# SWA half of the mix transpose moved from TensorE and PSUM bank 6 to a VectorE block transpose with GpSimd quadrant copies

A Trainium2 kernel in raw Bass, reviewed for correctness before it was run.

## The reference

~~~python
import jax, jax.numpy as jnp
from jax import lax
import numpy as np
D_MODEL = 1024
BATCH = 1
SEQ = 256
DEPTH = 2
HEAD_DIM = 64
MOBA_HEADS = 8
SWA_HEADS = 8
SWA_KV_HEADS = 2
MOBA_WIDTH = MOBA_HEADS * HEAD_DIM
SWA_WIDTH = SWA_HEADS * HEAD_DIM
SWA_KV_WIDTH = SWA_KV_HEADS * HEAD_DIM
MIX_WIDTH = MOBA_WIDTH + SWA_WIDTH
IN_WIDTH = 3 * MOBA_WIDTH + SWA_WIDTH + 2 * SWA_KV_WIDTH
MOBA_BLOCK = 256
MOBA_TOPK = 3
MOBA_Q_CHUNK = 32
SWA_WINDOW = 128
D_FF = -(-8 * D_MODEL // (3 * 256)) * 256
ROPE_THETA = 10000.0
EPS = 1e-6
NEG_INF = -1e30
SPLIT_OFFSETS = [MOBA_WIDTH, 2 * MOBA_WIDTH, 3 * MOBA_WIDTH,
                 3 * MOBA_WIDTH + SWA_WIDTH, 3 * MOBA_WIDTH + SWA_WIDTH + SWA_KV_WIDTH]
kernel_name = "hymba_moba_swa_sink_sandwich_trunk"
def rms_norm(x, g):
    xf = x.astype(jnp.float32)
    y = xf * lax.rsqrt(jnp.mean(xf * xf, axis=-1, keepdims=True) + EPS)
    return (y * g.astype(jnp.float32)).astype(x.dtype)
def rope_tables(seq):
    inv = 1.0 / (ROPE_THETA ** (jnp.arange(0, HEAD_DIM, 2, dtype=jnp.float32) / HEAD_DIM))
    ang = jnp.arange(seq, dtype=jnp.float32)[:, None] * inv[None, :]
    return jnp.cos(ang), jnp.sin(ang)
def apply_rope(x, cos, sin):
    x1, x2 = jnp.split(x.astype(jnp.float32), 2, axis=-1)
    c = cos[None, :, None, :]
    s = sin[None, :, None, :]
    return jnp.concatenate([x1 * c - x2 * s, x2 * c + x1 * s], axis=-1).astype(x.dtype)
def moba_attention(q, k, v):
    b, s, h, d = q.shape
    nb = -(-s // MOBA_BLOCK)
    pad = nb * MOBA_BLOCK - s
    scale = d ** -0.5
    qh = jnp.transpose(q, (0, 2, 1, 3))
    def to_blocks(a):
        a = jnp.pad(jnp.transpose(a, (0, 2, 1, 3)), ((0, 0), (0, 0), (0, pad), (0, 0)))
        return a.reshape(b, h, nb, MOBA_BLOCK, d)
    kb, vb = to_blocks(k), to_blocks(v)
    k_mean = jnp.mean(kb.astype(jnp.float32), axis=3)
    q_blk = jnp.arange(s) // MOBA_BLOCK
    gate = jnp.einsum('bhtd,bhnd->bhtn', qh.astype(jnp.float32), k_mean)
    fully_past = jnp.arange(nb)[None, :] < q_blk[:, None]
    gate = jnp.where(fully_past, gate, -jnp.inf)
    n_sel = min(MOBA_TOPK, nb)
    _, sel = lax.top_k(gate, n_sel)
    nc = s // MOBA_Q_CHUNK
    def to_chunks(a):
        a = a.reshape(a.shape[:2] + (nc, MOBA_Q_CHUNK) + a.shape[3:])
        return jnp.moveaxis(a, 2, 0)
    bi = jnp.arange(b)[:, None, None, None]
    hi = jnp.arange(h)[None, :, None, None]
    def chunk_fn(args):
        qc, selc, ci = args
        t = ci * MOBA_Q_CHUNK + jnp.arange(MOBA_Q_CHUNK)
        blk = t[0] // MOBA_BLOCK
        ks = kb[bi, hi, selc]
        vs = vb[bi, hi, selc]
        valid = jnp.arange(n_sel) < blk
        lp = jnp.einsum('bhcd,bhcjkd->bhcjk', qc, ks,
                        preferred_element_type=jnp.float32) * scale
        lp = jnp.where(valid[None, None, None, :, None], lp, NEG_INF)
        lp = lp.reshape(b, h, MOBA_Q_CHUNK, n_sel * MOBA_BLOCK)
        k_own = lax.dynamic_index_in_dim(kb, blk, axis=2, keepdims=False)
        v_own = lax.dynamic_index_in_dim(vb, blk, axis=2, keepdims=False)
        lo = jnp.einsum('bhcd,bhkd->bhck', qc, k_own,
                        preferred_element_type=jnp.float32) * scale
        kpos = blk * MOBA_BLOCK + jnp.arange(MOBA_BLOCK)
        lo = jnp.where(kpos[None, :] <= t[:, None], lo, NEG_INF)
        p = jax.nn.softmax(jnp.concatenate([lp, lo], axis=-1), axis=-1)
        pp = p[..., :n_sel * MOBA_BLOCK].reshape(b, h, MOBA_Q_CHUNK, n_sel, MOBA_BLOCK)
        po = p[..., n_sel * MOBA_BLOCK:]
        return (jnp.einsum('bhcjk,bhcjkd->bhcd', pp.astype(v.dtype), vs)
                + jnp.einsum('bhck,bhkd->bhcd', po.astype(v.dtype), v_own))
    o = lax.map(chunk_fn, (to_chunks(qh), to_chunks(sel), jnp.arange(nc)))
    o = jnp.moveaxis(o, 0, 2).reshape(b, h, s, d)
    return jnp.transpose(o, (0, 2, 1, 3))
def swa_sink_attention(q, k, v, sinks):
    b, s, hq, d = q.shape
    hkv = k.shape[2]
    g = hq // hkv
    w = SWA_WINDOW
    nblk = s // w
    scale = d ** -0.5
    qb = q.reshape(b, nblk, w, hkv, g, d)
    def band(a):
        ab = a.reshape(b, nblk, w, hkv, d)
        prev = jnp.pad(ab, ((0, 0), (1, 0), (0, 0), (0, 0), (0, 0)))[:, :-1]
        return jnp.concatenate([prev, ab], axis=2)
    kb, vb = band(k), band(v)
    logits = jnp.einsum('bnqhgd,bnphd->bhgnqp', qb, kb,
                        preferred_element_type=jnp.float32) * scale
    qpos = jnp.arange(nblk)[:, None, None] * w + jnp.arange(w)[None, :, None]
    kpos = jnp.arange(nblk)[:, None, None] * w - w + jnp.arange(2 * w)[None, None, :]
    diff = qpos - kpos
    mask = (diff >= 0) & (diff < w) & (kpos >= 0)
    logits = jnp.where(mask, logits, NEG_INF)
    sink = jnp.broadcast_to(sinks.astype(jnp.float32).reshape(hkv, g)[None, :, :, None, None, None],
                            logits.shape[:-1] + (1,))
    p = jax.nn.softmax(jnp.concatenate([logits, sink], axis=-1), axis=-1)[..., :-1]
    o = jnp.einsum('bhgnqp,bnphd->bnqhgd', p.astype(v.dtype), vb)
    return o.reshape(b, s, hq, d)
def hybrid_layer(x, cos, sin, w_in, b_in, w_out, g_attn_pre, g_attn_post, g_moba_out,
                 g_swa_out, sinks, g_ffn_pre, g_ffn_post, w_gate, w_up, w_down):
    b, s, _ = x.shape
    h = rms_norm(x, g_attn_pre)
    proj = jnp.einsum('bsd,de->bse', h, w_in) + b_in
    mq, mk, mv, sq, sk, sv = jnp.split(proj, SPLIT_OFFSETS, axis=-1)
    mq = apply_rope(mq.reshape(b, s, MOBA_HEADS, HEAD_DIM), cos, sin)
    mk = apply_rope(mk.reshape(b, s, MOBA_HEADS, HEAD_DIM), cos, sin)
    mv = mv.reshape(b, s, MOBA_HEADS, HEAD_DIM)
    sq = apply_rope(sq.reshape(b, s, SWA_HEADS, HEAD_DIM), cos, sin)
    sk = apply_rope(sk.reshape(b, s, SWA_KV_HEADS, HEAD_DIM), cos, sin)
    sv = sv.reshape(b, s, SWA_KV_HEADS, HEAD_DIM)
    mo = rms_norm(moba_attention(mq, mk, mv).reshape(b, s, MOBA_WIDTH), g_moba_out)
    so = rms_norm(swa_sink_attention(sq, sk, sv, sinks).reshape(b, s, SWA_WIDTH), g_swa_out)
    mix = jnp.concatenate([mo, so], axis=-1)
    x = x + rms_norm(jnp.einsum('bse,ed->bsd', mix, w_out), g_attn_post)
    h = rms_norm(x, g_ffn_pre)
    f = jax.nn.silu(jnp.einsum('bsd,df->bsf', h, w_gate)) * jnp.einsum('bsd,df->bsf', h, w_up)
    x = x + rms_norm(jnp.einsum('bsf,fd->bsd', f, w_down), g_ffn_post)
    return x
def setup_inputs(seed: int = 0) -> dict:
    key = jax.random.key(seed)
    ks = jax.random.split(key, 16)
    f32 = jnp.float32
    def nrm(k, shape, scale):
        return jax.random.normal(k, shape, f32) * scale
    def gain(k, width):
        return 1.0 + 0.05 * jax.random.normal(k, (DEPTH, width), f32)
    return {
        "x": jax.random.normal(ks[0], (BATCH, SEQ, D_MODEL), f32),
        "w_in": nrm(ks[1], (DEPTH, D_MODEL, IN_WIDTH), D_MODEL ** -0.5),
        "b_in": nrm(ks[2], (DEPTH, IN_WIDTH), 0.02),
        "w_out": nrm(ks[3], (DEPTH, MIX_WIDTH, D_MODEL), MIX_WIDTH ** -0.5),
        "g_attn_pre": gain(ks[4], D_MODEL),
        "g_attn_post": gain(ks[5], D_MODEL),
        "g_moba_out": gain(ks[6], MOBA_WIDTH),
        "g_swa_out": gain(ks[7], SWA_WIDTH),
        "attn_sinks": nrm(ks[8], (DEPTH, SWA_HEADS), 0.5),
        "g_ffn_pre": gain(ks[9], D_MODEL),
        "g_ffn_post": gain(ks[10], D_MODEL),
        "w_gate": nrm(ks[11], (DEPTH, D_MODEL, D_FF), D_MODEL ** -0.5),
        "w_up": nrm(ks[12], (DEPTH, D_MODEL, D_FF), D_MODEL ** -0.5),
        "w_down": nrm(ks[13], (DEPTH, D_FF, D_MODEL), D_FF ** -0.5),
    }
def reference(x, w_in, b_in, w_out, g_attn_pre, g_attn_post, g_moba_out, g_swa_out,
              attn_sinks, g_ffn_pre, g_ffn_post, w_gate, w_up, w_down):
    cos, sin = rope_tables(x.shape[1])
    for i in range(DEPTH):
        x = hybrid_layer(x, cos, sin, w_in[i], b_in[i], w_out[i], g_attn_pre[i], g_attn_post[i],
                         g_moba_out[i], g_swa_out[i], attn_sinks[i], g_ffn_pre[i], g_ffn_post[i],
                         w_gate[i], w_up[i], w_down[i])
    return x
_drawn_inputs = setup_inputs
def setup_inputs(seed=0):
    import zlib
    import numpy as np
    out = dict(_drawn_inputs(seed))
    spreads = {}
    factors = {'attn_sinks': 3.348}
    for name, (base, spread) in spreads.items():
        noise = np.random.default_rng([zlib.crc32(name.encode()), seed]).standard_normal(out[name].shape)
        drawn = base * np.exp(spread * noise) if base else spread * noise
        out[name] = __import__('jax').numpy.asarray(drawn.astype(out[name].dtype))
    for name, factor in factors.items():
        out[name] = (out[name] * factor).astype(out[name].dtype)
    return out
~~~

## The kernel before

This version passed the check below.

Parts that the change does not touch are left out, as marked.

~~~python
from contextlib import ExitStack
import concourse.bass as bass
from concourse import mybir
F32 = mybir.dt.float32
F32R = mybir.dt.float32r
BF16 = mybir.dt.bfloat16
ACT = mybir.ActivationFunctionType
ALU = mybir.AluOpType
AX = mybir.AxisListType
P = 128
D = 1024
T = 2
SEQ = P * T
HEAD = 64
HEADS = 8
GROUP = HEADS * HEAD
KV = 2 * HEAD
IN = 4 * GROUP + 2 * KV
FF = 2816
BANK = 512
SCALE = HEAD ** -0.5
EPS = 1e-6
NEG = -1e30
MOBA, SWA = 0, 1
BLOCK = 2048
BLOCKS = [("in", 0, 8, 3 * GROUP + GROUP, 256)]
for col in (3 * GROUP, GROUP, 0, 2 * GROUP):
    BLOCKS += [("in", k, 4, col, BANK) for k in (0, 4)]
FIRST_OUT = len(BLOCKS)
BLOCKS += [("out", k, 4, col, BANK) for k in (4, 0) for col in (0, BANK)]
FIRST_FFN = len(BLOCKS)
FFN_CHUNKS = -(-FF // BANK)
for c in range(FF // BANK):
    BLOCKS += [(m, k, 4, c * BANK, BANK) for m in ("gate", "up") for k in (0, 4)]
LAST = FFN_CHUNKS - 1
LAST_COLS = FF - LAST * BANK
BLOCKS += [("both", k, 4, LAST * BANK, BANK) for k in (0, 4)]
FIRST_DOWN = len(BLOCKS)
KF = FF // P
FAST = 3
FAST_CHUNKS = 2
RAW_AT = []
# ... lines 43 to 47 left out
FIRST_LATE = len(BLOCKS)
BLOCKS += [("down", k, 2, 0, D) for k in (14, 16, 18, 20)]
NB = len(BLOCKS)
LOADED = [b for b in range(NB) if BLOCKS[b][0] != "sum"]
NL = len(LOADED)
PROJ_COLS = [(4 * GROUP, 256), (3 * GROUP, BANK), (GROUP, BANK), (0, BANK), (2 * GROUP, BANK)]
EARLY = {0: ((0, 2), (2, 4), (4, 6), (6, 8)), 1: ((0, 2), (2, 4))}
RAW = 3
SLOTS = 4
SUMS = 2
# ... lines 58 to 79 left out
ROUNDS = [(0, (0, 1, 2, 3)), (1, (0, 1)), (1, (2, 3))]
class Order:
    def __init__(self, names):
# ... lines 83 to 85 left out
        self.said = 0
    def tick(self, name):
        assert self.names[self.said % self.n] == name, (self.names[self.said % self.n], name)
        self.said += 1
# ... lines 90 to 93 left out
HOLDS = [[] for _ in range(8)]
# ... lines 95 to 106 left out
        if c < LAST:
            HOLDS[3 - 2 * t].append(("up", c, t))
for c in range(2):
    HOLDS[2 + c].append(("down", 0, c))
    HOLDS[c].append(("down", 1, c))
for j in range(2):
    HOLDS[4 + j].append(("ht", 0, j, 1))
    for g in (SWA, MOBA):
        for r in range(3 if g == SWA else 2):
            HOLDS[4 + j] += [("scores", g, r, j), ("pt", g, r, j)]
    HOLDS[4 + j].append(("ht", 1, j, 1))
HOLDS[6] += [("ht", 0, 0, 0), ("qk", 0, 0), ("qk", 1, 0), ("qk", 0, 1), ("qk", 1, 1), ("qk", 2, 0), ("qk", 2, 1),
             ("qk", 3, 0), ("qk", 3, 1), ("mix", SWA, 0), ("mix", SWA, 1), ("mix", MOBA, 0), ("mix", MOBA, 1),
             ("ht", 1, 0, 0)]
HOLDS[7] += [("ht", 0, 1, 0), ("proj", 0, 1), ("pv", SWA, 0), ("pv", SWA, 1), ("pv", MOBA, 0), ("pv", MOBA, 1), ("ht", 1, 1, 0)]
BANK_OF = {name: b for b in range(8) for name in HOLDS[b]}
def trunk(nc, x_in, b_in, g_attn_pre, g_attn_post, g_moba, g_swa, sinks_in,
          g_ffn_pre, g_ffn_post, w_blocks, rope_in, first_lead_in, first_rest_in, second_in, out):
    depth = b_in.shape[0]
    with ExitStack() as ctx:
        def sb(name, shape, dt=F32):
            return ctx.enter_context(nc.sbuf_tensor(name, shape, dt))
        def sem(name):
            return ctx.enter_context(nc.semaphore(name))
        x = sb("x", [P, T, D])
        actT = {s: sb("actT_" + s, [P, D // P, SEQ], F32R) for s in "hl"}
        fT = {s: sb("fT_" + s, [P, 33, P], F32R) for s in "hl"}
        raw = sb("raw", [P, RAW, BLOCK])
        w = {s: sb("w_" + s, [P, SLOTS, BLOCK], F32R) for s in "hl"}
        gains = sb("gains", [P, 2 * D])
        gain_a = gains[:, 0:D]
        gain_ffn = gains[:, D:2 * D]
        bias = gain_ffn.rearrange("p (a n) -> p a n", a=2)
        gain_b = sb("gain_b", [P, D])
        work = sb("work", [P, 11, BANK])
        stage = work[:, 0, :]
        roped = {(ci, t): work[:, 1 + (T * ci + t - T) % 3, :] for ci in range(1, 4) for t in range(T)}
        probs, probsT = ({(g, r): work[:, (at - 4 if (g, r) == (MOBA, 2) else at):][:, 0:2, :]
                          for g in (SWA, MOBA) for r in range(3)} for at in (4, 6))
# ... lines 146 to 150 left out
        LEAD = D // P
# ... lines 152 to 155 left out
              for t in range(T)]
        still = work[:, 9, :].bitcast(BF16)
        silu = [work[:, 2 + t, :] for t in range(T)]
        f = [work[:, 8 + t, :] for t in range(T)]
        squares = [work[:, 6 + t, :] for t in range(T)]
        crossed = [work[:, 4 + t, :] for t in range(T)]
        with ExitStack() as mixers:
            def mixer_sb(name, shape):
                return mixers.enter_context(nc.sbuf_tensor(name, shape, F32))
            v = {MOBA: mixer_sb("v_moba", [P, T, GROUP]), SWA: mixer_sb("v_swa", [P, T, KV])}
            qT = {g: mixer_sb(f"qT_{g}", [P, 4, SEQ]) for g in (MOBA, SWA)}
            kT = {MOBA: mixer_sb("kT_0", [P, 4, SEQ]), SWA: mixer_sb("kT_1", [P, 1, SEQ])}
        fX = {s: sb("fX_" + s, [P, 18, P], F32R) for s in "hl"}
        sums = [gains[:].rearrange("p (a n) -> p a n", a=2), work_row[:, 0:4 * BANK].rearrange("p (a n) -> p a n", a=2)]
        m1_sum = rope_tmp
        u4, u2, u3, u7 = (work[:, q, :] for q in (0, 2, 3, 2))
        ident = sb("ident", [P, P])
        masks = sb("masks", [P, 4, P], BF16)
        rope = sb("rope", [P, 2, T, HEAD // 2])
        cos, sin = rope[:, 0], rope[:, 1]
        sinks = sb("sinks", [P, 2, 4])
        neg_max = sb("neg_max", [P, 2, T, 2, 4])
        row_sum = sb("row_sum", [P, 2, T, 2, 4])
        neg_sinks = sb("neg_sinks", [P, 2, 4])
        sink_exp = sb("sink_exp", [P, 2, 4])
        norms = sb("norms", [P, 16])
# ... lines 182 to 187 left out
        bank = [ctx.enter_context(nc.psum_tensor(f"bank{b}", [P, BANK], F32)) for b in range(8)]
# ... lines 189 to 217 left out
        rstd_x_ready = sem("rstd_x_ready")
        squares_y = sem("squares_y")
        rstd_y_ready = sem("rstd_y_ready")
        rotated = sem("rotated")
        max_ready = sem("max_ready")
        sink_arg_ready = sem("sink_arg_ready")
        neg_sinks_ready = sem("neg_sinks_ready")
        sink_exp_ready = sem("sink_exp_ready")
        probsT_used = sem("probsT_used")
        o_ready = sem("o_ready")
        rstd_o_ready = sem("rstd_o_ready")
        o_scaled = sem("o_scaled")
        eps_added = sem("eps_added")
        last_eps_ready = sem("last_eps_ready")
        last_sum_ready = sem("last_sum_ready")
        half_ready = sem("half_ready")
        squares_ready = [sem(f"squares_ready{t}") for t in range(T)]
        crossed_in = sem("crossed_in")
        f_hi_ready = sem("f_hi_ready")
        last_silu_ready = sem("last_silu_ready")
        f_lo_ready = sem("f_lo_ready")
        s_added = sem("s_added")
        s_hi_ready = sem("s_hi_ready")
        s_lo_ready = sem("s_lo_ready")
        sums_ready = sem("sums_ready")
# ... lines 243 to 248 left out
        HELD = [Order(names) for names in HOLDS]
        USED = Order([b for b in range(NB) if not completes(b, T - 1)])
        tiles = [(ph, t) for ph in range(2) for t in range(T)]
        X_READY, ROWS, SQ_X, R_X, R_Y = (Order(tiles) for _ in range(5))
        SQ_Y = Order([(ph, t, c) for ph, t in tiles for c in range(2)])
        groups = [(SWA, 0), (SWA, 1), (MOBA, 0), (MOBA, 1)]
        O_READY, R_O, O_SCALED = (Order(groups) for _ in range(3))
# ... lines 256 to 259 left out
        rounds = [(g, r) for g in (SWA, MOBA) for r in range(3)]
        MAX = Order([(g, r, j) for g, r in rounds for j in range(2)])
        PV = Order([(g, r, j) for g, r in rounds for j in range(2) if r == 1 or j == 0])
        SINK_ARG, SINK_EXP = Order([0, 1]), Order([0, 1])
        HIT = Order([("ht", 0, 0, 0), ("ht", 0, 0, 1), ("ht", 0, 1, 0), ("ht", 0, 1, 1), ("mix", SWA, 0),
                     ("mix", SWA, 1), ("mix", MOBA, 0), ("mix", MOBA, 1), ("ht", 1, 0, 0), ("ht", 1, 0, 1),
                     ("ht", 1, 1, 0), ("ht", 1, 1, 1)])
        F_PARTS = Order([(c, t) for c in range(FFN_CHUNKS) for t in range(T)])
        def transposed(name):
            if name[0] == "ht":
                return actT, 4 * name[3], 4, name[2]
            return actT, 4 * name[1], 4, name[2]
        def f_blocks(c):
            return min(4, KF - 4 * c)
        def f_count(L, c):
            return L * FFN_CHUNKS + c + 1
        def f_view(c, t):
            return crossed[t][:, 0:f_blocks(c) * P].rearrange("p (i k b) -> p k i b", i=4, b=32)
        def f_odd(c, t, u):
            return crossed[t].rearrange("p (i k u b) -> p u k i b", i=4, u=2, b=32)[:, u]
        def fast_pairs(c):
            return min(2, FAST - 2 * c)
        def f_tiles(s, c, t):
            if c == 0:
                return fT[s][:, 4 * t:4 + 2 * t, :]
# ... lines 285 to 305 left out
        def early_cols(b, p):
            n = BLOCKS[b][4]
            return slice(EARLY[b][p][0] * n, EARLY[b][p][1] * n)
        def tokens(t):
            return slice(t * P, (t + 1) * P)
        def broadcast(row, width):
# ... lines 312 to 314 left out
        def _(sp):
# ... lines 316 to 385 left out
            for c in range(2):
                sp.wait_ge(half_ready, c + 1)
                cols = slice(c * BANK, (c + 1) * BANK)
                sp.dma_start(out[0, tokens(1), cols], x[:, 1, cols]).then_inc(out_done, 16)
            sp.wait_ge(out_done, 16 * 3)
        @block.gpsimd
        def _(pool):
# ... lines 393 to 396 left out
            for t in range(T):
# ... lines 398 to 405 left out
                pool.sem_inc(rows_ready, 1)
            nc.gpsimd.memset(ident[:], 0.0).then_inc(const_ready, 1)
            nc.gpsimd.memset(masks[:], 0.0).then_inc(const_ready, 1)
            nc.gpsimd.memset(minus_half, -0.5).then_inc(const_ready, 1)
            nc.gpsimd.memset(eps, EPS).then_inc(const_ready, 1)
            pool.wait_ge(const_ready, 4)
            nc.gpsimd.affine_select(out=ident[:], in_=ident[:], compare_op=ALU.not_equal, fill=1.0, base=0,
                                    pattern=[[-1, P]], channel_multiplier=1).then_inc(const_ready, 1)
# ... lines 414 to 418 left out
            PER_LAYER = 12
            n_step = [0]
            def link(L, ins):
                n_step[0] += 1
                ins.then_inc(pool_step, 1)
                pool.wait_ge(pool_step, n_step[0])
            def rms_x(L, ph, t):
                pool.wait_ge(squares_x, SQ_X.done(L, (ph, t)))
                nc.gpsimd.tensor_tensor(ss_x[:, t:t + 1], ss_x[:, t:t + 1], eps, ALU.add).then_inc(eps_added, 1)
                pool.wait_ge(eps_added, R_X.done(L, (ph, t)))
                nc.gpsimd.tensor_tensor(rstd_x[:, t:t + 1], ss_x[:, t:t + 1], minus_half, ALU.pow
                                        ).then_inc(rstd_x_ready, 1)
                R_X.tick((ph, t))
            def rms_y(L, ph, t):
                pool.wait_ge(squares_y, SQ_Y.done(L, (ph, t, 0)))
                add = nc.gpsimd.tensor_tensor(ss_y[:, t, 0:1], ss_y[:, t, 0:1], eps, ALU.add)
                if (L, ph, t) == (depth - 1, 1, 1):
# ... lines 436 to 438 left out
                if (L, ph, t) == (depth - 1, 1, 1):
                    pool.wait_ge(last_sum_ready, 1)
                else:
                    pool.wait_ge(squares_y, SQ_Y.done(L, (ph, t, 1)))
                    link(L, nc.gpsimd.tensor_tensor(ss_y[:, t, 0:1], ss_y[:, t, 0:1], ss_y[:, t, 1:2], ALU.add))
                nc.gpsimd.tensor_tensor(rstd_y[:, t:t + 1], ss_y[:, t, 0:1], minus_half, ALU.pow
                                        ).then_inc(rstd_y_ready, 1)
                R_Y.tick((ph, t))
            def rms_o(L, g, t):
                b = BANK_OF["pv", g, t]
                pool.wait_ge(drained[b], HELD[b].done(L, ("pv", g, t)) + 1)
                link(L, nc.gpsimd.tensor_tensor(ss_o[:, t:t + 1], ss_o[:, t:t + 1], eps, ALU.add))
                nc.gpsimd.tensor_tensor(rstd_o[:, t:t + 1], ss_o[:, t:t + 1], minus_half, ALU.pow
                                        ).then_inc(rstd_o_ready, 1)
                R_O.tick((g, t))
            def exchange(L, c):
                for t in range(T):
                    pool.wait_ge(squares_ready[t], f_count(L, c))
                if L or c:
                    pool.wait_ge(f_lo_ready, F_PARTS.before(L, (c, 0)))
                if 0 < c <= FAST_CHUNKS:
                    pool.wait_ge(s_added, FAST_CHUNKS * L + c)
                n = 32 * f_blocks(c)
                for i in range(4):
                    for j in range(4):
                        ins = nc.gpsimd.tensor_copy(work[32 * j:32 * j + 32, 4:6, i * n:(i + 1) * n],
                                                    work[32 * i:32 * i + 32, 6:8, j * n:(j + 1) * n])
                ins.then_inc(crossed_in, 1)
            pool.wait_ge(const_ready, 8)
            rms_x(0, 0, 0)
            rms_x(0, 0, 1)
            for L in range(depth):
                rms_o(L, SWA, 0)
                rms_o(L, SWA, 1)
                rms_o(L, MOBA, 0)
                rms_o(L, MOBA, 1)
                rms_y(L, 0, 0)
                rms_x(L, 1, 0)
                rms_y(L, 0, 1)
                rms_x(L, 1, 1)
                for c in range(FFN_CHUNKS):
                    exchange(L, c)
                rms_y(L, 1, 0)
                if L < depth - 1:
                    rms_x(L + 1, 0, 0)
                rms_y(L, 1, 1)
                if L < depth - 1:
# ... lines 486 to 488 left out
        def _(act):
            def hi(L, b, wait=True):
                m, k0 = BLOCKS[b][0:2]
                if m == "sum":
                    act.wait_ge(sums_ready, sums_done(L, k0 // 2))
                else:
                    r = raw_slot(L, b)
                    act.wait_ge(raw_in[r], raw_done(L, b))
                last = before(b)
                if last < 0 and completes(last % NB, T - 1):
                    pass
                elif completes(last % NB, T - 1):
                    name = completes(last, T - 1)[-1]
                    act.wait_ge(full[BANK_OF[name]], HELD[BANK_OF[name]].done(L, name))
                elif wait:
                    act.wait_ge(block_used, USED.done(L, last % NB) + (USED.n if last >= 0 else 0))
                if m == "sum":
                    nc.scalar.activation(w["h"][:, slot(L, b), :].rearrange("p (a n) -> p a n", a=2), sums_of(k0 // 2),
                                         ACT.Copy).then_inc(hi_ready, 1)
                else:
                    at = BANK if m == "raw" else 0
                    nc.scalar.activation(w["h"][:, slot(L, b), at:], raw[:, r, at:], ACT.Copy).then_inc(hi_ready, 1)
            def hi_early(b, p):
                cols = early_cols(b, p)
                act.wait_ge(group_in[p] if b == 0 else part_in.get((b, p), raw_in[b]), 16)
                nc.scalar.activation(w["h"][:, b, cols], raw[:, b, cols] if b else first_raw[p], ACT.Copy
                                     ).then_inc(hi_part.get((b, p), hi_ready), 1)
            def hiT_early(t, k0, k1):
                for k in range(k0, k1):
                    act.wait_ge(group_in[k // 2], 16)
                    nc.scalar.activation(actT["h"][:, k, tokens(t)], xT[t][k], ACT.Copy, scale=gT[:, k:k + 1]
                                         ).then_inc(hiT_first[t], 1)
            def after(L, b):
                for c in freed_by(b):
                    hi(L, c)
            def hiT(L, name):
                b = BANK_OF[name]
                dst, k, nk, t = transposed(name)
                act.wait_ge(full[b], HELD[b].done(L, name))
                nc.scalar.activation(dst["h"][:, k:k + nk, tokens(t)],
                                     bank[b][:, 0:nk * P].rearrange("p (k n) -> p k n", k=nk), ACT.Copy
                                     ).then_inc(hiT_ready, 1)
                HIT.tick(name)
            def hi_f(L, c, t):
                act.wait_ge(crossed_in, f_count(L, c))
                nc.scalar.activation(f_part("h", c, t), f_from(c, t), ACT.Copy).then_inc(f_hi_ready, 1)
                F_PARTS.tick((c, t))
            def hi_s(L, c):
                act.wait_ge(s_added, FAST_CHUNKS * L + c + 1)
                nc.scalar.activation(s_tiles("h", c), s_raw(c).rearrange("p s k n -> p (s k) n"), ACT.Copy
                                     ).then_inc(s_hi_ready, 1)
            def keep_m1(L):
                act.wait_ge(block_used, USED.done(L, FIRST_LATE - 2) + USED.n)
                nc.scalar.activation(m1_sum, products[0][:], ACT.Copy).then_inc(m1_kept, 1)
            def sum_x(L, ph, t):
                into = junk[ph][t] if (L, ph) != (0, 0) else work[:, 10 - t, :].bitcast(BF16)
# ... lines 545 to 547 left out
            def sum_y(L, ph, t, halves=(0, 1)):
                for c in halves:
                    name = ("down" if ph else "out", t, c)
                    b = BANK_OF[name]
                    act.wait_ge(full[b], HELD[b].done(L, name))
                    nc.scalar.activation(y[t][:, c, :], bank[b][:], ACT.Square, scale=D ** -0.5,
                                         accum_out=ss_y[:, t, c:c + 1]).then_inc(squares_y, 1)
                    SQ_Y.tick((ph, t, c))
            def keep_qk(L, ci, t):
                b = BANK_OF["qk", ci, t]
                act.wait_ge(full[b], HELD[b].done(L, ("qk", ci, t)))
                dst = (kT[SWA], qT[SWA], kT[MOBA], qT[MOBA])[ci]
                n = dst.shape[1]
                nc.scalar.activation(dst[:, :, tokens(t)], bank[b][:, 0:n * P].rearrange("p (i n) -> p i n", i=n),
                                     ACT.Copy).then_inc(drained[b], 1)
            def exps(L, g, r):
                t, pairs = ROUNDS[r]
                keys = P * (t + 1)
                for j in range(2):
                    b = BANK_OF["scores", g, r, j]
                    act.wait_ge(max_ready, MAX.done(L, (g, r, j)))
                    if (g, r) not in ((SWA, 0), (MOBA, 2)):
                        pg, pr = rounds[rounds.index((g, r)) - 1]
                        act.wait_ge(full[4 + j], HELD[4 + j].done(L, ("pt", pg, pr, j)))
                    for n, i in enumerate(pairs):
                        last = nc.scalar.activation(probs[g, r][:, j, n * keys:(n + 1) * keys],
# ... lines 574 to 577 left out
            def keep_probsT(L, g, r):
                for j in range(2):
                    b = BANK_OF["pt", g, r, j]
                    act.wait_ge(full[b], HELD[b].done(L, ("pt", g, r, j)))
                    if (g, r) not in ((SWA, 0), (MOBA, 2)):
                        pg, pr = rounds[rounds.index((g, r)) - 1]
                        if j == 0 or pr == 1:
                            act.wait_ge(probsT_used, PV.done(L, (pg, pr, j)))
                        else:
                            act.wait_ge(full[7], HELD[7].done(L, ("pv", pg, ROUNDS[pr][0])))
                    nc.scalar.activation(probsT[g, r][:, j, :], bank[b][:], ACT.Copy).then_inc(drained[b], 1)
            def sink_exps(L, t):
                act.wait_ge(sink_arg_ready, SINK_ARG.done(L, t))
                nc.scalar.activation(sink_exp[:], sink_exp[:], ACT.Exp).then_inc(sink_exp_ready, 1)
                SINK_EXP.tick(t)
            def sum_o(L, g, t):
                b = BANK_OF["pv", g, t]
                act.wait_ge(o_ready, O_READY.done(L, (g, t)))
                nc.scalar.activation(bank[b][:], o[t], ACT.Square, scale=GROUP ** -0.5, accum_out=ss_o[:, t:t + 1]
                                     ).then_inc(drained[b], 1)
            def silus(L, c, t):
                n = min(BANK, FF - c * BANK)
                name = ("gate" if c < LAST else "both", c, t)
                b = BANK_OF[name]
                act.wait_ge(full[b], HELD[b].done(L, name))
                if c == 0:
                    act.wait_ge(rstd_x_ready, R_X.done(L, (1, t)))
                else:
                    bu = BANK_OF["up", c - 1, t]
                    act.wait_ge(drained[bu], HELD[bu].done(L, ("up", c - 1, t)) + 1)
                nc.scalar.activation(silu[t][:, 0:n], bank[b][:, 0:n], ACT.Silu, scale=rstd_x[:, t:t + 1]
                                     ).then_inc(drained[b] if c < LAST else last_silu_ready, 1)
# ... lines 610 to 617 left out
            hi(0, 3)
            act.wait_ge(x_in_done[0], 16)
            sum_x(0, 0, 0)
            act.wait_ge(x_in_done[1], 16)
            act.wait_ge(full[BANK_OF["proj", 0, 0]], HELD[BANK_OF["proj", 0, 0]].done(0, ("proj", 0, 0)))
            sum_x(0, 0, 1)
            for L in range(depth):
# ... lines 625 to 650 left out
                if L == 0:
                    after(L, 4)
                exps(L, SWA, 2)
                sink_exps(L, 1)
                keep_qk(L, 2, 1)
                keep_probsT(L, SWA, 2)
                after(L, 5)
                keep_qk(L, 3, 0)
                after(L, 6)
                keep_qk(L, 3, 1)
                exps(L, MOBA, 0)
                sum_o(L, SWA, 1)
                hiT(L, ("mix", SWA, 0))
                keep_probsT(L, MOBA, 0)
                after(L, 7)
                after(L, 8)
                sum_o(L, MOBA, 0)
                exps(L, MOBA, 1)
                hiT(L, ("mix", SWA, 1))
                exps(L, MOBA, 2)
                keep_probsT(L, MOBA, 1)
                hiT(L, ("mix", MOBA, 0))
                keep_probsT(L, MOBA, 2)
                sum_o(L, MOBA, 1)
                sum_y(L, 0, 0)
                hiT(L, ("mix", MOBA, 1))
                after(L, 9)
                act.wait_ge(x_ready, X_READY.done(L, (0, 0)))
                sum_x(L, 1, 0)
                after(L, 10)
                hiT(L, ("ht", 1, 0, 0))
# ... lines 682 to 685 left out
                after(L, 12)
                act.wait_ge(x_ready, X_READY.done(L, (0, 1)))
                sum_x(L, 1, 1)
                hiT(L, ("ht", 1, 1, 0))
# ... lines 690 to 722 left out
                if L < depth - 1:
                    hi(L + 1, 0)
                    act.wait_ge(x_ready, X_READY.done(L, (1, 0)))
                    sum_x(L + 1, 0, 0)
                    hiT(L + 1, ("ht", 0, 0, 0))
# ... lines 728 to 731 left out
                if L < depth - 1:
                    hi(L + 1, 3)
                    act.wait_ge(x_ready, X_READY.done(L, (1, 1)))
                    sum_x(L + 1, 0, 1)
        @block.vector
        def _(dve):
            PER_LAYER = 14 + 2 * FAST_CHUNKS + 2 * FAST + 4
            n_step = [0]
            def link(L, ins):
                n_step[0] += 1
                ins.then_inc(dve_step, 1)
                dve.wait_ge(dve_step, n_step[0])
            def lo(L, b):
# ... lines 745 to 750 left out
                else:
                    at = BANK if m == "raw" else 0
                    nc.vector.tensor_tensor(w["l"][:, slot(L, b), at:], raw[:, raw_slot(L, b), at:],
                                            w["h"][:, slot(L, b), at:].bitcast(F32), ALU.subtract).then_inc(lo_ready, 1)
            def after(L, b):
                for c in freed_by(b):
                    lo(L, c)
            def lo_early(b, p):
# ... lines 759 to 763 left out
                nc.vector.tensor_tensor(w["l"][:, b, cols], raw[:, b, cols] if b else first_raw[p], w["h"][:, b, cols].bitcast(F32),
                                        ALU.subtract).then_inc(lo_part.get((b, p), lo_ready), 1)
            def loT_early(t, k0, k1):
                for k in range(k0, k1):
                    dve.wait_ge(hiT_first[t], k + 1)
                    nc.vector.scalar_tensor_tensor(actT["l"][:, k, tokens(t)], xT[t][k], gT[:, k:k + 1],
                                                   actT["h"][:, k, tokens(t)].bitcast(F32), ALU.mult, ALU.subtract
                                                   ).then_inc(loT_first[t], 1)
            def loT(L, name):
                b = BANK_OF[name]
                dst, k, nk, t = transposed(name)
                dve.wait_ge(hiT_ready, HIT.done(L, name))
                nc.vector.tensor_tensor(dst["l"][:, k:k + nk, tokens(t)],
                                        bank[b][:, 0:nk * P].rearrange("p (k n) -> p k n", k=nk),
                                        dst["h"][:, k:k + nk, tokens(t)].bitcast(F32), ALU.subtract
                                        ).then_inc(drained[b], 1)
            def scale_rows(L, ph, t):
                if ph == 0:
                    dve.wait_ge(gain_a_in, L * 3 * 16)
                else:
                    dve.wait_ge(gain_ffn_in, (L + 1) * 16)
                gain = gain_ffn if ph else gain_a
                nc.vector.tensor_tensor(y[t].rearrange("p a n -> p (a n)"), x[:, t, :], gain, ALU.mult
                                        ).then_inc(rows_ready, 1)
                ROWS.tick((ph, t))
            def project(L, ci, t, turn=True):
                b = BANK_OF["proj", ci, t]
                n = PROJ_COLS[ci][1]
                if t == 0:
# ... lines 793 to 809 left out
            def rotate(L, ci, t, n):
# ... lines 811 to 815 left out
                if (ci, t) in ((2, 1), (3, 0), (3, 1)):
                    past = {(2, 1): (1, 0), (3, 0): (1, 1), (3, 1): (2, 0)}[ci, t]
                    held = BANK_OF[("qk", *past)]
                    dve.wait_ge(full[held], HELD[held].done(L, ("qk", *past)))
                dve.wait_ge(drained[b], HELD[b].done(L, ("proj", ci, t)) + 1)
                whole = [P, heads, 2, half]
# ... lines 822 to 833 left out
            def maxima(L, g, r):
# ... lines 835 to 845 left out
                for j in range(2):
                    b = BANK_OF["scores", g, r, j]
                    dve.wait_ge(full[b], HELD[b].done(L, ("scores", g, r, j)))
                    for q, head in enumerate(pairs):
                        own = bank[b][:, q * keys:(q + 1) * keys]
                        ins = nc.vector.tensor_tensor_reduce(
                            own, own, mask, -SCALE, neg_sinks[:, j, head:head + 1] if g == SWA else -NEG,
                            ALU.add, ALU.min, neg_max[:, g, t, j, head:head + 1])
                    ins.then_inc(max_ready, 1)
                    MAX.tick((g, r, j))
                if g == SWA and r != 1:
# ... lines 857 to 868 left out
                nc.vector.tensor_tensor(o[t].rearrange("p (h d) -> p h d", h=HEADS),
                                        bank[b][:].rearrange("p (h d) -> p h d", h=HEADS),
                                        sums.unsqueeze(2).broadcast_to([P, HEADS, HEAD]), ALU.mult
                                        ).then_inc(o_ready, 1)
                O_READY.tick((g, t))
            def scale_o(L, g, t):
                if (g, t) == (SWA, 0):
                    dve.wait_ge(gain_a_in, (L * 3 + 2) * 16)
                dve.wait_ge(rstd_o_ready, R_O.done(L, (g, t)))
                nc.vector.scalar_tensor_tensor(o[t], o[t], rstd_o[:, t:t + 1], gain_a[:, g * GROUP:(g + 1) * GROUP],
                                               ALU.mult, ALU.mult).then_inc(o_scaled, 1)
                O_SCALED.tick((g, t))
            def scale_y(L, ph, t):
                for c in range(2):
                    name = ("down" if ph else "out", t, c)
                    b = BANK_OF[name]
                    if (t, c) == (0, 0):
                        dve.wait_ge(gain_b_in, (L * 2 + ph + 1) * 16)
                    dve.wait_ge(squares_y, SQ_Y.done(L, (ph, t, c)))
                    if (L, ph, t, c) == (depth - 1, 1, 1, 1):
                        dve.wait_ge(last_eps_ready, 1)
                        nc.vector.tensor_tensor(ss_y[:, t, 0:1], ss_y[:, t, 0:1], ss_y[:, t, 1:2], ALU.add
                                                ).then_inc(last_sum_ready, 1)
                    nc.vector.tensor_tensor(y[t][:, c, :], bank[b][:], gain_b[:, c * BANK:(c + 1) * BANK], ALU.mult
                                            ).then_inc(drained[b], 1)
# ... lines 894 to 938 left out
            def add_s(L, c):
# ... lines 940 to 946 left out
                link(L, nc.vector.tensor_tensor(s2, s1, a11, ALU.subtract))
                nc.vector.tensor_tensor(s4, a12, s2, ALU.subtract).then_inc(s_added, 1)
            def lo_s(L, c):
                dve.wait_ge(s_hi_ready, FAST_CHUNKS * L + c + 1)
# ... lines 951 to 994 left out
            for L in range(depth):
# ... lines 996 to 1022 left out
                    normalise(L, SWA, 0)
                    maxima(L, SWA, 1)
                project(L, 2, 1)
                if L:
                    after(L, 3)
                    project(L, 3, 0)
                    maxima(L, SWA, 2)
                else:
                    maxima(L, SWA, 2)
                    after(L, 3)
                    project(L, 3, 0)
                scale_o(L, SWA, 0)
                after(L, 4)
                project(L, 3, 1)
                after(L, 5)
                maxima(L, MOBA, 0)
                normalise(L, SWA, 1)
                project(L, 4, 0)
                after(L, 6)
                scale_o(L, SWA, 1)
                loT(L, ("mix", SWA, 0))
                project(L, 4, 1)
                normalise(L, MOBA, 0)
                maxima(L, MOBA, 1)
                maxima(L, MOBA, 2)
                scale_o(L, MOBA, 0)
                loT(L, ("mix", SWA, 1))
                after(L, 7)
                after(L, 8)
                loT(L, ("mix", MOBA, 0))
                normalise(L, MOBA, 1)
                scale_o(L, MOBA, 1)
                scale_y(L, 0, 0)
                update_x(L, 0, 0)
                loT(L, ("mix", MOBA, 1))
                dve.wait_ge(x_ready, X_READY.done(L, (0, 0)))
                scale_rows(L, 1, 0)
                after(L, 9)
                loT(L, ("ht", 1, 0, 0))
# ... lines 1062 to 1143 left out
        def _(pe):
# ... lines 1145 to 1335 left out
            USED.tick(1)
            pe.wait_ge(const_ready, 8)
            for L in range(depth):
                if L == 0:
# ... lines 1340 to 1389 left out
                multiply(L, 1, 6, (0,))
                probs_transposed(L, SWA, 2, 0)
                multiply(L, 1, 6, (1,))
                probs_transposed(L, SWA, 2, 1)
                multiply(L, 0, 7)
                qk(L, 3, 0)
                multiply(L, 0, 8, (0,))
                values(L, SWA, 2, 0)
                values(L, SWA, 2, 1)
                scores(L, MOBA, 0)
                qk(L, 3, 1)
                multiply(L, 0, 8, (1,))
                multiply(L, 1, 7, (0,))
                mix(L, SWA, 0)
                multiply(L, 1, 7, (1,))
                probs_transposed(L, MOBA, 0, 0)
                probs_transposed(L, MOBA, 0, 1)
                multiply(L, 1, 8)
                values(L, MOBA, 0, 0)
                values(L, MOBA, 0, 1)
                scores(L, MOBA, 1)
                scores(L, MOBA, 2)
                landed(L, ("mix", SWA, 0))
                multiply(L, 0, 9, (0,))
                mix(L, SWA, 1)
                multiply(L, 0, 9, (1,))
                probs_transposed(L, MOBA, 1, 0)
                probs_transposed(L, MOBA, 1, 1)
                multiply(L, 0, 10, (0,))
                mix(L, MOBA, 0)
                probs_transposed(L, MOBA, 2, 0)
                probs_transposed(L, MOBA, 2, 1)
                multiply(L, 0, 10, (1,))
                values(L, MOBA, 1, 0)
                values(L, MOBA, 1, 1)
                values(L, MOBA, 2, 0)
                values(L, MOBA, 2, 1)
                landed(L, ("mix", MOBA, 0))
                multiply(L, 0, 11)
                multiply(L, 0, 12)
                landed(L, ("mix", SWA, 1))
                multiply(L, 1, 9, (0,))
                mix(L, MOBA, 1)
                multiply(L, 1, 9, (1,))
                multiply(L, 1, 10)
                landed(L, ("mix", MOBA, 1))
                multiply(L, 1, 11, (0,))
                rows(L, 1, 0)
                multiply(L, 1, 11, (1,))
                multiply(L, 1, 12)
                rows_landed(L, 1, 0)
                b = FIRST_FFN
                multiply(L, 0, b)
# ... lines 1443 to 1469 left out
                multiply(L, 0, FIRST_LATE + 3)
                pe.wait_ge(joined, 4 * L + 4)
                multiply(L, 1, FIRST_LATE, (1,))
                multiply(L, 1, FIRST_LATE + 1)
# ... lines 1474 to 1479 left out
def kernel(**inputs):
# ... lines 1481 to 1508 left out
    args = [nc.dram_tensor("in_" + n, a.shape, mybir.dt.from_np(a.dtype), kind="ExternalInput").ap()
            for n, a in arrays.items()]
    args.append(nc.dram_tensor("out", (1, SEQ, D), F32, kind="ExternalOutput").ap())
# ... lines 1512 to 1515 left out
~~~

## The change

The change takes the transposes of the sliding-window attention output off TensorE and out of PSUM bank 6. VectorE transposes 32x32 squares of `o[t]` and GpSimd carries the squares between partition quadrants. ScalarE and VectorE then split the result into the high and low parts of `actT[:, 4:8]`. The four new buffers join the mixer allocations, and `fT` moves behind them to reuse that space, so TensorE can run its projections with fewer interruptions.

~~~diff
--- before.py
+++ after.py
@@ -115,9 +115,9 @@
         for r in range(3 if g == SWA else 2):
             HOLDS[4 + j] += [("scores", g, r, j), ("pt", g, r, j)]
     HOLDS[4 + j].append(("ht", 1, j, 1))
 HOLDS[6] += [("ht", 0, 0, 0), ("qk", 0, 0), ("qk", 1, 0), ("qk", 0, 1), ("qk", 1, 1), ("qk", 2, 0), ("qk", 2, 1),
-             ("qk", 3, 0), ("qk", 3, 1), ("mix", SWA, 0), ("mix", SWA, 1), ("mix", MOBA, 0), ("mix", MOBA, 1),
+             ("qk", 3, 0), ("qk", 3, 1), ("mix", MOBA, 0), ("mix", MOBA, 1),
              ("ht", 1, 0, 0)]
 HOLDS[7] += [("ht", 0, 1, 0), ("proj", 0, 1), ("pv", SWA, 0), ("pv", SWA, 1), ("pv", MOBA, 0), ("pv", MOBA, 1), ("ht", 1, 1, 0)]
 BANK_OF = {name: b for b in range(8) for name in HOLDS[b]}
 def trunk(nc, x_in, b_in, g_attn_pre, g_attn_post, g_moba, g_swa, sinks_in,
@@ -129,9 +129,8 @@
         def sem(name):
             return ctx.enter_context(nc.semaphore(name))
         x = sb("x", [P, T, D])
         actT = {s: sb("actT_" + s, [P, D // P, SEQ], F32R) for s in "hl"}
-        fT = {s: sb("fT_" + s, [P, 33, P], F32R) for s in "hl"}
         raw = sb("raw", [P, RAW, BLOCK])
         w = {s: sb("w_" + s, [P, SLOTS, BLOCK], F32R) for s in "hl"}
         gains = sb("gains", [P, 2 * D])
         gain_a = gains[:, 0:D]
@@ -164,9 +163,12 @@
                 return mixers.enter_context(nc.sbuf_tensor(name, shape, F32))
             v = {MOBA: mixer_sb("v_moba", [P, T, GROUP]), SWA: mixer_sb("v_swa", [P, T, KV])}
             qT = {g: mixer_sb(f"qT_{g}", [P, 4, SEQ]) for g in (MOBA, SWA)}
             kT = {MOBA: mixer_sb("kT_0", [P, 4, SEQ]), SWA: mixer_sb("kT_1", [P, 1, SEQ])}
+            mixed_squares, mixed_crossed = ([mixer_sb(f"mixed_{kind}{t}", [P, GROUP]) for t in range(T)]
+                                            for kind in ("squares", "crossed"))
         fX = {s: sb("fX_" + s, [P, 18, P], F32R) for s in "hl"}
+        fT = {s: sb("fT_" + s, [P, 33, P], F32R) for s in "hl"}
         sums = [gains[:].rearrange("p (a n) -> p a n", a=2), work_row[:, 0:4 * BANK].rearrange("p (a n) -> p a n", a=2)]
         m1_sum = rope_tmp
         u4, u2, u3, u7 = (work[:, q, :] for q in (0, 2, 3, 2))
         ident = sb("ident", [P, P])
@@ -226,8 +228,11 @@
         probsT_used = sem("probsT_used")
         o_ready = sem("o_ready")
         rstd_o_ready = sem("rstd_o_ready")
         o_scaled = sem("o_scaled")
+        mixed_squares_ready = sem("mixed_squares_ready")
+        mixed_crossed_in = sem("mixed_crossed_in")
+        mixed_lo_ready = sem("mixed_lo_ready")
         eps_added = sem("eps_added")
         last_eps_ready = sem("last_eps_ready")
         last_sum_ready = sem("last_sum_ready")
         half_ready = sem("half_ready")
@@ -268,8 +273,12 @@
         def transposed(name):
             if name[0] == "ht":
                 return actT, 4 * name[3], 4, name[2]
             return actT, 4 * name[1], 4, name[2]
+        def mixed_view(t):
+            return mixed_crossed[t].rearrange("p (i k b) -> p k i b", i=4, b=32)
+        def mixed_part(s, t):
+            return actT[s][:, 4:8, tokens(t)].rearrange("p k (i b) -> p k i b", b=32)
         def f_blocks(c):
             return min(4, KF - 4 * c)
         def f_count(L, c):
             return L * FFN_CHUNKS + c + 1
@@ -450,8 +459,15 @@
                 link(L, nc.gpsimd.tensor_tensor(ss_o[:, t:t + 1], ss_o[:, t:t + 1], eps, ALU.add))
                 nc.gpsimd.tensor_tensor(rstd_o[:, t:t + 1], ss_o[:, t:t + 1], minus_half, ALU.pow
                                         ).then_inc(rstd_o_ready, 1)
                 R_O.tick((g, t))
+            def carry_mixed(L, t):
+                pool.wait_ge(mixed_squares_ready, T * L + t + 1)
+                for i in range(4):
+                    for j in range(4):
+                        ins = nc.gpsimd.tensor_copy(mixed_crossed[t][32 * j:32 * j + 32, i * P:(i + 1) * P],
+                                                    mixed_squares[t][32 * i:32 * i + 32, j * P:(j + 1) * P])
+                ins.then_inc(mixed_crossed_in, 1)
             def exchange(L, c):
                 for t in range(T):
                     pool.wait_ge(squares_ready[t], f_count(L, c))
                 if L or c:
@@ -468,9 +484,11 @@
             rms_x(0, 0, 0)
             rms_x(0, 0, 1)
             for L in range(depth):
                 rms_o(L, SWA, 0)
+                carry_mixed(L, 0)
                 rms_o(L, SWA, 1)
+                carry_mixed(L, 1)
                 rms_o(L, MOBA, 0)
                 rms_o(L, MOBA, 1)
                 rms_y(L, 0, 0)
                 rms_x(L, 1, 0)
@@ -528,8 +546,12 @@
                 nc.scalar.activation(dst["h"][:, k:k + nk, tokens(t)],
                                      bank[b][:, 0:nk * P].rearrange("p (k n) -> p k n", k=nk), ACT.Copy
                                      ).then_inc(hiT_ready, 1)
                 HIT.tick(name)
+            def hi_mixed(L, t):
+                act.wait_ge(mixed_crossed_in, T * L + t + 1)
+                nc.scalar.activation(mixed_part("h", t), mixed_view(t), ACT.Copy).then_inc(hiT_ready, 1)
+                HIT.tick(("mix", SWA, t))
             def hi_f(L, c, t):
                 act.wait_ge(crossed_in, f_count(L, c))
                 nc.scalar.activation(f_part("h", c, t), f_from(c, t), ACT.Copy).then_inc(f_hi_ready, 1)
                 F_PARTS.tick((c, t))
@@ -659,15 +681,15 @@
                 after(L, 6)
                 keep_qk(L, 3, 1)
                 exps(L, MOBA, 0)
                 sum_o(L, SWA, 1)
-                hiT(L, ("mix", SWA, 0))
+                hi_mixed(L, 0)
                 keep_probsT(L, MOBA, 0)
                 after(L, 7)
                 after(L, 8)
                 sum_o(L, MOBA, 0)
                 exps(L, MOBA, 1)
-                hiT(L, ("mix", SWA, 1))
+                hi_mixed(L, 1)
                 exps(L, MOBA, 2)
                 keep_probsT(L, MOBA, 1)
                 hiT(L, ("mix", MOBA, 0))
                 keep_probsT(L, MOBA, 2)
@@ -776,8 +798,12 @@
                 nc.vector.tensor_tensor(dst["l"][:, k:k + nk, tokens(t)],
                                         bank[b][:, 0:nk * P].rearrange("p (k n) -> p k n", k=nk),
                                         dst["h"][:, k:k + nk, tokens(t)].bitcast(F32), ALU.subtract
                                         ).then_inc(drained[b], 1)
+            def lo_mixed(L, t):
+                dve.wait_ge(hiT_ready, HIT.done(L, ("mix", SWA, t)))
+                nc.vector.tensor_tensor(mixed_part("l", t), mixed_view(t), mixed_part("h", t).bitcast(F32), ALU.subtract
+                                        ).then_inc(mixed_lo_ready, 1)
             def scale_rows(L, ph, t):
                 if ph == 0:
                     dve.wait_ge(gain_a_in, L * 3 * 16)
                 else:
@@ -877,8 +903,13 @@
                 dve.wait_ge(rstd_o_ready, R_O.done(L, (g, t)))
                 nc.vector.scalar_tensor_tensor(o[t], o[t], rstd_o[:, t:t + 1], gain_a[:, g * GROUP:(g + 1) * GROUP],
                                                ALU.mult, ALU.mult).then_inc(o_scaled, 1)
                 O_SCALED.tick((g, t))
+            def squares_mixed(L, t):
+                dve.wait_ge(o_scaled, O_SCALED.done(L, (SWA, t)))
+                nc.vector.transpose(mixed_squares[t].rearrange("p (j k b) -> p j k b", j=4, b=32),
+                                    o[t].rearrange("p (k j b) -> p j k b", j=4, b=32)
+                                    ).then_inc(mixed_squares_ready, 1)
             def scale_y(L, ph, t):
                 for c in range(2):
                     name = ("down" if ph else "out", t, c)
                     b = BANK_OF[name]
@@ -1031,23 +1062,25 @@
                     maxima(L, SWA, 2)
                     after(L, 3)
                     project(L, 3, 0)
                 scale_o(L, SWA, 0)
+                squares_mixed(L, 0)
                 after(L, 4)
                 project(L, 3, 1)
                 after(L, 5)
                 maxima(L, MOBA, 0)
                 normalise(L, SWA, 1)
                 project(L, 4, 0)
                 after(L, 6)
                 scale_o(L, SWA, 1)
-                loT(L, ("mix", SWA, 0))
+                squares_mixed(L, 1)
+                lo_mixed(L, 0)
                 project(L, 4, 1)
                 normalise(L, MOBA, 0)
                 maxima(L, MOBA, 1)
                 maxima(L, MOBA, 2)
                 scale_o(L, MOBA, 0)
-                loT(L, ("mix", SWA, 1))
+                lo_mixed(L, 1)
                 after(L, 7)
                 after(L, 8)
                 loT(L, ("mix", MOBA, 0))
                 normalise(L, MOBA, 1)
@@ -1398,22 +1431,18 @@
                 values(L, SWA, 2, 1)
                 scores(L, MOBA, 0)
                 qk(L, 3, 1)
                 multiply(L, 0, 8, (1,))
-                multiply(L, 1, 7, (0,))
-                mix(L, SWA, 0)
-                multiply(L, 1, 7, (1,))
+                multiply(L, 1, 7)
                 probs_transposed(L, MOBA, 0, 0)
                 probs_transposed(L, MOBA, 0, 1)
                 multiply(L, 1, 8)
                 values(L, MOBA, 0, 0)
                 values(L, MOBA, 0, 1)
                 scores(L, MOBA, 1)
                 scores(L, MOBA, 2)
-                landed(L, ("mix", SWA, 0))
-                multiply(L, 0, 9, (0,))
-                mix(L, SWA, 1)
-                multiply(L, 0, 9, (1,))
+                pe.wait_ge(mixed_lo_ready, T * L + 1)
+                multiply(L, 0, 9)
                 probs_transposed(L, MOBA, 1, 0)
                 probs_transposed(L, MOBA, 1, 1)
                 multiply(L, 0, 10, (0,))
                 mix(L, MOBA, 0)
@@ -1426,9 +1455,9 @@
                 values(L, MOBA, 2, 1)
                 landed(L, ("mix", MOBA, 0))
                 multiply(L, 0, 11)
                 multiply(L, 0, 12)
-                landed(L, ("mix", SWA, 1))
+                pe.wait_ge(mixed_lo_ready, T * L + 2)
                 multiply(L, 1, 9, (0,))
                 mix(L, MOBA, 1)
                 multiply(L, 1, 9, (1,))
                 multiply(L, 1, 10)
~~~

## The check

The check is the build for the chip, then a run in the instruction-level simulator with its race detector on. The run must end, and the outputs must be finite and agree with the reference within bounds. The ways it can end:

A. it passes
B. a data race: two accesses to the same memory (SBUF, PSUM or DRAM) that nothing orders, a PSUM bank conflict among them
C. a semaphore race: a wait that different increments can meet, or an increment or clear that is not ordered with a wait and can change what the wait sees
D. deadlock or hang: instructions wait on each other for ever, whether the build finds the cycle, the simulator stops, or the run times out
E. NaN or inf turns up in an output or on the way
F. wrong values: finite, but they differ from the reference by more than the check allows
G. a read of memory that was never written or still holds another tile's data, or an access out of bounds
H. the build refuses the kernel: no space, an operand or instruction that the hardware rules do not allow, or a check of the builder such as low-precision accumulation
I. the chip stops the program with an error

## The review, before the run

**Least trusted: the write of `actT["h"][:, 4:8, tokens(0)]` in `hi_mixed(L, 0)`.**
- Before, `hiT(L, ("mix", SWA, 0))` waited on `full[6]` of a transpose that TensorE issued after `multiply(L, 0, 8, (1,))`. That wait also protected the old contents of `actT`.
- Block 8 is `("in", 4, 4, 2 * GROUP, BANK)`, so this multiply reads `actT` tiles from 4:8 for tokens(0), whichever half `(1,)` names.
- Now `hi_mixed` waits only on `mixed_crossed_in`. That chain is GpSimd `carry_mixed(L, 0)`, VectorE `squares_mixed(L, 0)`, then `scale_o(L, SWA, 0)`. None of it waits for `project(L, 4, 0)`, the first VectorE step that needs block 8 for t=0.
- The earlier ScalarE waits do not help. `after(L, 6)` concerns a weight slot freed before block 7. `exps(L, MOBA, 0)` follows `scores(L, MOBA, 0)`. `sum_o(L, SWA, 1)` follows `values(L, SWA, 2, ·)`.
- The latest TensorE event ScalarE knows is `qk(L, 3, 1)`, through `keep_qk(L, 3, 1)`. TensorE issues `multiply(L, 0, 8, (1,))` directly after that.
- The read and the overwrite are therefore unordered. Likely timing puts the read first, but no semaphore states it.

The sibling writes are ordered.
- `hi_mixed(L, 1)` follows `after(L, 8)`, `sum_o(L, MOBA, 0)` and `exps(L, MOBA, 1)`, all of which imply `multiply(L, 1, 8)` is done.
- `lo_mixed(L, 0)` and `lo_mixed(L, 1)` follow `project(L, 4, 0)` and `project(L, 4, 1)` on VectorE.

**Second doubt: layout.**
- The output view `"p (j k b) -> p j k b"` only splits a contiguous row, while the input view `"p (k j b) -> p j k b"` also swaps k and j. With j=k=4 the shapes agree, and output block (j, k) takes the input's block at 128k+32j.
- The Trainium skill's page "VectorE: DVE Perf Modes" says 32x32 blocks are transposed independently, so block n lands at block n.
- After `carry_mixed` and `mixed_view`, partition 32j+b of tile 4+k holds feature 128k+32j+b. The former transpose presumably gave 128k+32j+b, and the `w_out` blocks are unchanged.
- For example, j=1, k=0 receives feature 32+b, which belongs there. A slip in these views would give large finite errors if the run reaches the comparison.

**Storage overlap: safe.**
- The old mixer buffers take 18432 bytes per partition, exactly the size of `fX`. The new ones occupy 18432 to 26624 and alias the first 16 tiles of `fT_h`.
- `hi_f` waits on `crossed_in`, which follows `squares_ready` from VectorE after `lo_mixed`. GpSimd's reads of `mixed_squares` precede `exchange` in its own order.
- In the next layer, `squares_mixed` depends on attention values that TensorE computes after the previous down products.
- Total space does not grow.

**Reuse of the new buffers: safe.** `lo_mixed` waits on `hiT_ready`, which follows `mixed_crossed_in`. The next layer's VectorE and GpSimd writes therefore come after all old readers. `o[t]` is rewritten by `normalise(L, MOBA, t)` only after `lo_mixed(L, t)`.

**Counts: safe.** Each new semaphore rises twice per layer. Waits are `T * L + t + 1`, or `T * L + 1` and `T * L + 2` on TensorE. Only the last of 16 GpSimd copies signals, as the existing `exchange` does. `HIT` keeps its order. Bank 6 loses the same two holds on both `full` and `drained`.

**Deadlock: none found.** `carry_mixed(L, 0)` needs only `rms_o(L, SWA, 0)` and VectorE work before `normalise(L, SWA, 1)`. TensorE waits for `mixed_lo_ready` after issuing the scores VectorE needs.

**Operands and numerics: safe.** The views have three free dimensions, as the FFN path's views do. Every byte read is written first. The `h`/`l` split itself is unchanged.

The unordered overwrite should be reported during simulation, before outputs are compared.

Chances: A 5%, B 61%, C 1%, D 2%, E 1%, F 26%, G 1%, H 3%, I 0%.

Forecast: B

## The result

The version failed with a data race.

~~~text
RaceCondition: Single-core race (core 0)
WRITE(actT_h) without proper synchronization with prior op READ(actT_h) which is PE instruction #390, but this WRITE is only synchronized with PE instructions through #388.
Prior Instruction I-3237 :  PE Matmult out=[dt.float32@bank2_set:[[512, 128], [1, 512]]] in=[dt.float32r@w_l_set+1024:[[8192, 128], [1, 512]], dt.float32r@actT_h_set+1536:[[2048, 128], [1, 128]]] start_tensor_calc=False stop_tensor_calc=False tile_size=(128, 128) tile_position=(0, 0) 
Current Instruction I-1010 : ACT Activation wait:S[mixed_crossed_in]>=1 out=[dt.float32r@actT_h_set+1024:[[2048, 128], [256, 4], [1, 128]]] in=[dt.float32@mixed_crossed0_set:[[512, 128], [32, 4], [128, 4], [1, 32]], 0, 1, 0] func=ActivationFunctionType.Copy  update:S[hiT_ready]++1
~~~

## The repair

A later version passed the same check. Against the failing version:

~~~diff
--- before.py
+++ after.py
@@ -461,18 +461,19 @@
                                         ).then_inc(rstd_o_ready, 1)
                 R_O.tick((g, t))
             def carry_mixed(L, t):
                 pool.wait_ge(mixed_squares_ready, T * L + t + 1)
                 for i in range(4):
                     for j in range(4):
                         ins = nc.gpsimd.tensor_copy(mixed_crossed[t][32 * j:32 * j + 32, i * P:(i + 1) * P],
                                                     mixed_squares[t][32 * i:32 * i + 32, j * P:(j + 1) * P])
                 ins.then_inc(mixed_crossed_in, 1)
+                pool.wait_ge(mixed_crossed_in, T * L + t + 1)
             def exchange(L, c):
                 for t in range(T):
                     pool.wait_ge(squares_ready[t], f_count(L, c))
                 if L or c:
                     pool.wait_ge(f_lo_ready, F_PARTS.before(L, (c, 0)))
                 if 0 < c <= FAST_CHUNKS:
                     pool.wait_ge(s_added, FAST_CHUNKS * L + c)
                 n = 32 * f_blocks(c)
                 for i in range(4):
@@ -543,18 +544,20 @@
                 b = BANK_OF[name]
                 dst, k, nk, t = transposed(name)
                 act.wait_ge(full[b], HELD[b].done(L, name))
                 nc.scalar.activation(dst["h"][:, k:k + nk, tokens(t)],
                                      bank[b][:, 0:nk * P].rearrange("p (k n) -> p k n", k=nk), ACT.Copy
                                      ).then_inc(hiT_ready, 1)
                 HIT.tick(name)
             def hi_mixed(L, t):
                 act.wait_ge(mixed_crossed_in, T * L + t + 1)
+                b = BANK_OF["proj", 4, t]
+                act.wait_ge(full[b], HELD[b].done(L, ("proj", 4, t)))
                 nc.scalar.activation(mixed_part("h", t), mixed_view(t), ACT.Copy).then_inc(hiT_ready, 1)
                 HIT.tick(("mix", SWA, t))
             def hi_f(L, c, t):
                 act.wait_ge(crossed_in, f_count(L, c))
                 nc.scalar.activation(f_part("h", c, t), f_from(c, t), ACT.Copy).then_inc(f_hi_ready, 1)
                 F_PARTS.tick((c, t))
             def hi_s(L, c):
                 act.wait_ge(s_added, FAST_CHUNKS * L + c + 1)
                 nc.scalar.activation(s_tiles("h", c), s_raw(c).rearrange("p s k n -> p (s k) n"), ACT.Copy
~~~

## Which parts matter

Each of these was run through the same check:

- only the part of the repair at lines 470 to 470 (from `def exchange(L, c):`) of the failing version: failed with a data race, as before
- only the part of the repair at lines 552 to 552 (from `nc.scalar.activation(mixed_part("h", t), mixed_view(t), ACT.Copy).then`) of the failing version: failed with a data race ("RaceCondition: Serialization hazard (Pool instruction with Q7 core 0 reading SBUF partitions 32-47 then Pool instruction with Q7 core 2 reading SBUF partitions 32-47): the earlier instruction is Pool instruction #27 and engine Pool is only synchronized with Pool instructions through #19 when the current instruction issues; two Q7 cores both reading, or both writing, the same 16 SBUF partitions at the same time can corrupt data and hang the Pool engine (seen on trn2 hardware). Make the Pool engine wait for the earlier instruction's completion before it is")

## Why

**First fault.** `hi_mixed(L, 0)` overwrites `actT["h"][:, 4:8, tokens(0)]` after a single wait, `act.wait_ge(mixed_crossed_in, T * L + t + 1)`. Those tiles still hold the layer input. TensorE reads them in `multiply(L, 0, 8, (1,))`, part of the projection of columns `2 * GROUP`.

The message's offsets identify the read.
- A row of `actT_h` is 8 × 256 = 2048 elements. The write starts at +1024 = 4 × 256 with step 256 and count 4, so it covers tiles 4 to 7 for tokens 0 to 127.
- The read starts at +1536 = 6 × 256, which is tile 6 for tokens 0.
- The weight operand starts at +1024 = 2 × 512, the third tile of a block 512 columns wide. A block with `k0 = 4` gives tile 6, and block 8 is `("in", 4, 4, 2 * GROUP, BANK)`.
- The threshold `mixed_crossed_in >= 1` is T·L + t + 1 with L = 0 and t = 0.

In the old code `hiT(L, ("mix", SWA, 0))` waited on `full[6]` for a transpose that TensorE issued after this multiply. Removing the transpose removed that ordering. The new chain runs through `carry_mixed`, `squares_mixed` and `scale_o`. Its VectorE steps precede `project(L, 4, 0)`, and its GpSimd step does not wait for that projection. ScalarE's latest visible TensorE event is `qk(L, 3, 1)`, issued just before the multiply. That fits "only synchronized with PE instructions through #388" against a read at #390. The exact place of #388 is in lines left out.

**Second fault, hidden behind the first.** After `carry_mixed(L, 0)` the Pool engine goes straight to `rms_o(L, SWA, 1)`. That waits on `drained[b]`, raised by `sum_o(L, SWA, 1)`, which ScalarE runs before `hi_mixed(L, 0)`. Nothing there implies that the copies have finished. The copies read 32 partitions each, while the `ss_o` add covers all 128.

Suppose #19 is the `pow` of `rms_o(0, SWA, 0)`, which precedes `mixed_squares_ready`, and the copies are numbered from #20. Then #24 to #27 are i = 1, j = 0 to 3, all reading partitions 32 to 63, and #27 fits the message. The later instruction is not printed; the `ss_o` add is the likely one.

The repaired version still has no waits between the 16 copies, and it passes. The checker therefore reports no hazard among them. On that numbering #27 writes partitions 96 to 127, yet the tool puts it on core 0. This suggests cores are counted from an operand's first partition, which is an inference.

**The repair.** Both parts are needed, as the runs show.
- The two ScalarE lines wait on `full[b]` for `("proj", 4, t)`, so TensorE has finished that projection before the overwrite. This cures the first race. Without them the run failed as before.
- `pool.wait_ge(mixed_crossed_in, T * L + t + 1)` holds Pool until the last copy completes. It cures the second race. Without it the Pool hazard appeared.

For t = 1 the ScalarE wait looks redundant. `exps(L, MOBA, 1)` depends on scores that TensorE issues after `multiply(L, 1, 8)`. Restricting the wait to t = 0 was not run.

The transpose views, the new buffers, the `fT` move and the other counts are untouched by the repair.

## On a chip

Yes: ScalarE could replace an activation operand before or while TensorE reads it, giving wrong MoBA values without an error if the timing goes that way; this rests on the code and on the Trainium skill's page "Trainium Architecture — The Big Picture", which calls unsynchronised access by independent engines a real hazard. How often the timing loses is not shown. For the Pool fault, the tool message itself says that such reads can corrupt data and hang the engine and were seen on trn2 hardware.

## The review in hindsight

The review named the fault and the letter. The deciding step was to ask what the removed wait on `full[6]` had protected, and to go through ScalarE's remaining waits for the latest TensorE event they imply, `qk(L, 3, 1)`. The tool's tile 6, tokens 0 and block with `k0 = 4` match it.

It missed the second race. It wrote "Only the last of 16 GpSimd copies signals, as the existing `exchange` does" and, for the storage overlap, relied on GpSimd's own order. It did not ask what Pool runs next. An `exchange` is followed by another, which waits for VectorE's `lo` of the previous chunk, or by `rms_y`, which waits for the down products. `carry_mixed(L, 0)` is followed by `rms_o(L, SWA, 1)`, whose wait implies nothing about the copies. The Trainium skill's page "GPSIMD Engine Reference" says consecutive Pool instructions are no barrier between its cores, which was reason to check.

The layout doubt, the review's stated ground for wrong values, did not hold. The later version keeps the same views and passes. What makes the layout right is the input view `"p (k j b) -> p j k b"`: with `carry_mixed` and `mixed_view` it puts feature 128k+32j+b on partition 32j+b of tile 4+k.

## What to carry to other kernels

When work moves to another engine, list what each removed wait protected besides its own data, above all the last reads of the destination buffer, and check that the new chain still comes after them. A first race report can hide a second one: here each half of the repair alone still failed.
